# A change to a kernel

A Trainium2 kernel in raw Bass. Each change is traced through the code before it is run; then its result is given, and at the end why.

## The inputs

From the reference program:

~~~python
D_MODEL = 1024
BATCH = 1
SEQ = 1024
DEPTH = 1
HEAD_DIM = 64
MIX_WIDTH = D_MODEL
NSA_HEADS = (MIX_WIDTH // 2) // HEAD_DIM
NSA_KV_GROUPS = 2
NSA_GROUP_SIZE = NSA_HEADS // NSA_KV_GROUPS
NSA_WIDTH = NSA_HEADS * HEAD_DIM
NSA_KV_WIDTH = NSA_KV_GROUPS * HEAD_DIM
CMP_BLOCK = 32
CMP_STRIDE = 16
CMP_HIDDEN = 256
SEL_BLOCK = 64
SEL_TOPK = 16
SEL_FORCE = 1e4
WINDOW = 512
Q_BLOCK = 128
RWKV_HEADS = (MIX_WIDTH - NSA_WIDTH) // HEAD_DIM
RWKV_WIDTH = RWKV_HEADS * HEAD_DIM
DECAY_LORA = 64
AAA_LORA = 64
GATE_LORA = 128
RWKV_GN_EPS = 64e-5
D_FF = 2816
MEM_TOKENS = 256
MEM_HEADS = 4
MEM_HEAD_DIM = D_MODEL // MEM_HEADS
ROPE_THETA = 10000.0
NORM_EPS = 1e-6
NEG_INF = -1e30
NSA_SPLITS = (NSA_WIDTH,) + (NSA_KV_WIDTH,) * 6 + (3 * NSA_HEADS,)
RWKV_SPLITS = (RWKV_WIDTH,) * 3 + (DECAY_LORA, AAA_LORA, GATE_LORA)
NSA_COLS = sum(NSA_SPLITS)
RWKV_COLS = sum(RWKV_SPLITS)
IN_COLS = NSA_COLS + RWKV_COLS
kernel_name = 'hybrid_nsa_rwkv7_macaron_block'
~~~

The reference program's inputs, by name, type and shape:

~~~text
x: float32 [1, 1024, 1024]
mem: float32 [1, 256, 1024]
ffn1_pre_g: float32 [1, 1024]
ffn1_w_gate: float32 [1, 1024, 2816]
ffn1_w_up: float32 [1, 1024, 2816]
ffn1_w_down: float32 [1, 2816, 1024]
ffn1_post_g: float32 [1, 1024]
mix_pre_g: float32 [1, 1024]
w_in: float32 [1, 1024, 3096]
cmp_pe_k: float32 [1, 32, 64]
cmp_w1_k: float32 [1, 2048, 256]
cmp_w2_k: float32 [1, 256, 64]
cmp_pe_v: float32 [1, 32, 64]
cmp_w1_v: float32 [1, 2048, 256]
cmp_w2_v: float32 [1, 256, 64]
nsa_out_g: float32 [1, 512]
rwkv_mu: float32 [1, 1792]
rwkv_w0: float32 [1, 512]
rwkv_w2: float32 [1, 64, 512]
rwkv_a0: float32 [1, 512]
rwkv_a2: float32 [1, 64, 512]
rwkv_g2: float32 [1, 128, 512]
rwkv_k_k: float32 [1, 512]
rwkv_k_a: float32 [1, 512]
rwkv_r_k: float32 [1, 512]
rwkv_gn_g: float32 [1, 512]
rwkv_gn_b: float32 [1, 512]
w_out: float32 [1, 1024, 1024]
mix_post_g: float32 [1, 1024]
mem_pre_g: float32 [1, 1024]
mem_kv_g: float32 [1, 1024]
mem_wq: float32 [1, 1024, 1024]
mem_wk: float32 [1, 1024, 1024]
mem_wv: float32 [1, 1024, 1024]
mem_wo: float32 [1, 1024, 1024]
mem_post_g: float32 [1, 1024]
ffn2_pre_g: float32 [1, 1024]
ffn2_w_gate: float32 [1, 1024, 2816]
ffn2_w_up: float32 [1, 1024, 2816]
ffn2_w_down: float32 [1, 2816, 1024]
ffn2_post_g: float32 [1, 1024]
~~~

## The kernel

This version passes the check below. Parts that the changes do not touch are left out, as marked.

~~~python
from contextlib import ExitStack, contextmanager, nullcontext
import numpy as np
import concourse.bass as bass
from concourse import mybir
P = 128
F32 = mybir.dt.float32
F32R = mybir.dt.float32r
ALU = mybir.AluOpType
ACT = mybir.ActivationFunctionType
AX_X = mybir.AxisListType.X
D = 1024
T = 1024
KD = D // P
TT = T // P
HALF = 512
NORM_EPS = 1e-6
GROUP_EPS = 64e-5
class Core:
    def __init__(self, nc):
        self.nc, self.taken = nc, []
        self.shared = None
    def sem(self, name):
        self.taken.append(self.nc.alloc_semaphore(name=name))
# ... lines 24 to 26 left out
    def pool_dma_sems(self, name, n):
        return [self.nc.alloc_semaphore(name=f"{name}{i}") for i in range(n)]
# ... lines 29 to 59 left out
        self.taken = []
# ... lines 61 to 64 left out
def ffn_products(core, tag, w_gate, w_up, w_down, kept_dram, hi, lo, y, consts, x_in, x_out, post_gain, first_gain=None, next_gain=None, work=None):
# ... lines 66 to 70 left out
    before, after = first_gain is not None, next_gain is not None
# ... lines 72 to 75 left out
    with core.stage() as ctx:
# ... lines 77 to 99 left out
        g_post, g_next, xn = work[:, 0, :], work[:, 1, :], work[:, 2:4, :]
# ... lines 101 to 108 left out
        split_lo = core.sem(f"{tag}_split_lo")
# ... lines 110 to 165 left out
        def turn_bank(n, t, h):
            bank = (4, 5, 6, 7) if n == 0 else (0, 1, 6, 7)
# ... lines 168 to 171 left out
        def _(sp):
# ... lines 173 to 201 left out
            sp.wait_ge(split_lo, 4)
# ... lines 203 to 206 left out
            sp.wait_ge(split_lo, split_at(1, A22))
# ... lines 208 to 210 left out
            with sp.Fori(2, LAST) as i:
                keep(i - 1, C12)
                sp.wait_ge(split_lo, split_at(i, A22))
# ... lines 214 to 217 left out
            sp.wait_ge(split_lo, split_at(LAST, A22))
# ... lines 219 to 252 left out
        def _(act):
# ... lines 254 to 263 left out
            def x_split(n, dst, src):
                act.wait_ge(summed_x, n)
                nc.scalar.copy(dst, src).then_inc(x_hi, 1)
# ... lines 267 to 313 left out
            def down_split(q, which):
                dst, src = ((d_hi, raw_d), (a_hi, raw_a))[which]
# ... lines 316 to 395 left out
        def _(dve):
            def first_lo(j):
                for k in range(2):
                    dve.wait_ge(split_hi, 2 * j + k + 1)
                    nc.vector.tensor_tensor(w_lo[:, 2 * j + k], w_of(j, k), w_hi[:, 2 * j + k].bitcast(F32),
                                            ALU.subtract).then_inc(split_lo, 1)
# ... lines 402 to 406 left out
            def w_split(i, s):
                dve.wait_ge(split_hi, split_at(i, s))
                nc.vector.tensor_tensor(w_lo[:, SLOT[s]], operand(s), w_hi[:, SLOT[s]].bitcast(F32),
                                        ALU.subtract).then_inc(split_lo, 1)
# ... lines 411 to 418 left out
            def x_sum(dst, a, b, op, wait=None):
                if wait:
                    dve.wait_ge(summed_x, wait)
                nc.vector.tensor_tensor(dst, a, b, op).then_inc(summed_x, 1)
# ... lines 423 to 589 left out
        def _(pe):
# ... lines 591 to 595 left out
            def plain(j, h):
                pe.wait_ge(split_lo, 2 * j + 2)
# ... lines 598 to 605 left out
            def seven(i, first=False):
                for s in range(7):
                    pe.wait_ge(split_lo, split_at(i, s))
# ... lines 609 to 642 left out
            def turn(n, src, t):
# ... lines 644 to 680 left out
            if after:
                for t in range(4, TT):
                    turn(2, xn, t)
# ... lines 684 to 755 left out
def in_order(engine, takes, needs, lag=None):
    lag = lag or {}
    users = {e: [] for e in needs}
    for e, before in needs.items():
        for x in before:
# ... lines 761 to 771 left out
    ready = {eng: {} for eng in ("pe", "dve", "act", "pool", "sp")}
    free, end, plan = dict.fromkeys(ready, 0.0), {}, []
    for e, n in missing.items():
        if not n:
            ready[engine[e]][e] = 0.0
    while any(ready.values()):
        at, eng = min((max(free[g], min(r.values())), g) for g, r in ready.items() if r)
        e = max((x for x, t in ready[eng].items() if t <= at), key=lambda x: rank[x])
        del ready[eng][e]
# ... lines 781 to 783 left out
        for x in users[e]:
            missing[x] -= 1
            if not missing[x]:
                ready[engine[x]][x] = max(end[y] for y in needs[x])
    assert len(plan) == len(needs)
    return plan
def joint_plan():
    engine, takes, needs = {}, {}, {}
    def event(e, eng, us, *after):
        engine[e], takes[e], needs[e] = eng, us, [x for x in after if x]
    for s in range(4 * UNITS):
# ... lines 795 to 798 left out
        event(("max", s), "dve", 0.25 + 1.1 * us + extra, ("score", s), u >= 2 and ("bank", FIRST_FILL[u - 1] - 1))
        event(("exp", s), "act", 0.4 + us + 2 * extra, ("max", s), s and ("exp", s - 1))
        event(("scale", s), "dve", 0.4 + 0.65 * us + extra, ("exp", s), s and ("scale", s - 1))
    for n, (u, f) in enumerate(FILLS):
        m = len(turns(u)[f])
        event(("bank", n), "pe", 0.23 * m, ("scale", last_step(u, f)), n and ("copy", n - 1))
        event(("copy", n), "act" if n % 2 else "dve", 0.1 + 0.25 * m, ("bank", n), n >= 2 and ("values", n - 2))
# ... lines 806 to 814 left out
    for c in range(NCH):
        for n, name in enumerate(PRODUCTS):
# ... lines 817 to 820 left out
            before = {"gram_b": [out_of("var", c - 2)],
# ... lines 822 to 832 left out
            if name[:2] == "tt":
                before = [("rw", c, last), out_of(f"y{lv}")]
            event(("rw", c, name), "pe", 0.92 if name in WIDE else 1.35 if name in ("s", "out") else 0.47, *before)
# ... lines 836 to 849 left out
def attend_and_recur(core, tag, rot_hi, rot_lo, kc_hi_dram, kc_lo_dram, v_tok, vc_dram, gates,
# ... lines 851 to 856 left out
    with core.stage() as ctx:
# ... lines 858 to 877 left out
        t_ps = psum(nc, ctx, f"{tag}_t_ps", [P, 4, P])
        o_ps = psum(nc, ctx, f"{tag}_o_ps", [P, 4, P])
# ... lines 880 to 935 left out
        def bank(j, k):
            return ps[j][:, k, 0:PAIRS * CH].rearrange("p (q c) -> p q c", c=CH)
# ... lines 938 to 946 left out
        def _(sp):
# ... lines 948 to 952 left out
            def load_op(c, which, dst):
                src = ops_dram[which].rearrange("(q p) t -> p q t", p=P)[:, :, chunk(c)]
                sp.dma_start(dst, src).then_inc(ops_in[c % 2], 16)
# ... lines 956 to 959 left out
            for c in range(2):
                for which, dst in enumerate((AR[c][:, :, 0, :], B[c][:], K[c][:], AR[c][:, :, 1, :])):
                    load_op(c, which, dst)
# ... lines 963 to 968 left out
            for dst, src in ((vs, v_tok[0]), (vw, v_tok[1])):
                sp.dma_start(dst[:], src.rearrange("(t p) c -> p t c", p=P)).then_inc(values_in, 16)
# ... lines 971 to 976 left out
            for e in plan:
# ... lines 978 to 980 left out
                if e[0] == "rw" and e[1] + 2 < NCH and e[2] in ("turn_k", "s", "out"):
                    c, j, name = e[1], e[1] % 2, e[2]
                    if name == "turn_k":
                        sp.wait_ge(products[j], through(pn, c, name))
                        for which, dst in enumerate((AR[j][:, :, 0, :], B[j][:], K[j][:])):
                            load_op(c + 2, which, dst)
# ... lines 987 to 1012 left out
        def _(pe):
# ... lines 1014 to 1039 left out
            def turn_probs(n):
# ... lines 1041 to 1044 left out
                for m, (br, blk, col) in enumerate(turns(u)[f]):
                    for h in range(2):
                        src = (sel if br == 1 else win)[:, u % 2, h, col:col + P]
                        mm = nc.tensor.transpose(t_ps[:, 2 * m + h, :], src, ident[:])
                mm.then_inc(flipped, 1)
            def values(n):
# ... lines 1051 to 1059 left out
                for m, (br, blk, col) in enumerate(blocks):
                    val = (vc[:, rows(g)], vs[:, blk, rows(g)], vw[:, blk, rows(g)])[br]
                    for h in range(2):
                        mm = nc.tensor.matmul(o_ps[rows(h), u % 2, :], val, probT[:, n % 2, 2 * m + h, :],
                                              start=(f == 0 and m == 0), stop=(br == 0))
                mm.then_inc(summed, 1)
            def tile_sum(i):
                pe.wait_ge(o_read, 2 * PAIRS * (i + 1))
                for pair in range(PAIRS):
                    mm = nc.tensor.matmul(o_ps[:, 2 + i % 2, :], mean_all[:], o_sq[:, pair, :],
                                          start=(pair == 0), stop=(pair == PAIRS - 1))
                mm.then_inc(tile_summed, 1)
            def recur(c, name):
# ... lines 1073 to 1089 left out
                def turn(k, src):
# ... lines 1091 to 1106 left out
                elif name == "turn_a":
# ... lines 1108 to 1110 left out
                    turn(1, AR[j][:, :, 0, :])
                elif name == "turn_b":
                    dve("gram_l")
                    turn(0, B[j])
                elif name == "turn_k":
                    act("turn_a")
                    turn(1, K[j])
# ... lines 1118 to 1173 left out
            for e in plan:
                if e[0] == "score":
                    score(e[1])
                elif e[0] == "bank":
# ... lines 1178 to 1184 left out
        def copy_probs(eng, copy, n):
# ... lines 1186 to 1189 left out
            copy(probT[:, n % 2, 0:m, :], t_ps[:, 0:m, :]).then_inc(copied[n % 2], 1)
# ... lines 1191 to 1196 left out
        def _(act):
# ... lines 1198 to 1206 left out
            def finish(u):
                i, pair = u // PAIRS, u % PAIRS
                act.wait_ge(summed, FIRST_FILL[u + 1])
                nc.scalar.copy(oT[:, pair, of_tile(i)], o_ps[:, u % 2, :]).then_inc(o_read, 1)
                if i and pair == 0:
                    act.wait_ge(tile_summed, i)
                nc.scalar.activation(o_sq[:, pair, :], o_ps[:, u % 2, :], ACT.Square).then_inc(o_read, 1)
            def tile_mean(i):
                act.wait_ge(tile_summed, i + 1)
                nc.scalar.activation(o_ms[:, of_tile(i)], o_ps[:, 2 + i % 2, :], ACT.Identity,
                                     bias=eps[:, 0:1]).then_inc(tile_ms, 1)
            def recur(c, name):
                j = c % 2
                act.wait_ge(products[j], through(pn, c, name))
                def copy(dst, src):
                    nc.scalar.copy(dst, src).then_inc(by_act[j], 1)
                if name == "turn_a":
                    copy(AX[j][:, :, 0, :], bank(j, 1))
                elif name == "turn_b":
                    copy(GB[j][:, :, 2, :], bank(j, 0))
                elif name == "turn_k":
                    copy(Ktok[j][:], bank(j, 1))
                elif name == "x":
                    copy(AX[j][:, :, 1, :], bank(j, 0))
                elif name[0] == "y":
                    copy(Y1[j][:], bank(j, 0))
                elif name == "wu":
                    copy(WU[j][:], wide(j, 1))
                elif name == "out":
                    copy(yb[j][:], bank(j, 0))
                else:
                    nc.scalar.activation(y_var[:, :, chunk(c)], bank(j, 0), ACT.Identity, bias=eps[:, 1:2]).then_inc(by_act[j], 1)
            for dst, name in ((m_gram, "m_gram"), (m_low, "m_low"), (m_one, "m_one"), (m_lev, "m_lev"), (eye, "eye"),
                              (mean_pair, "mean_pair"), (mean_all, "mean_all")):
                act.dma_start(dst[:], a[name]).then_inc(masks_in, 16)
            for dst, name in ((causal, "causal"), (window, "window"), (cmp_mask, "cmp"), (row_ok, "row_ok")):
                act.dma_start(dst[:], a[f"mask_{name}"]).then_inc(shapes_in, 16)
            for e in plan:
                if e[0] == "exp":
# ... lines 1246 to 1259 left out
        def _(dve):
# ... lines 1261 to 1273 left out
            def scale(s):
# ... lines 1275 to 1282 left out
                before = s + min(2 * u + (k == 3), 2 * PAIRS)
                dve.wait_ge(weighted, before + 1)
                if i == 0 and k >= 2:
                    nc.vector.tensor_tensor(coef[:, s % 8, 0:1], coef[:, s % 8, 0:1], row_ok[:], ALU.mult).then_inc(weighted, 1)
                    dve.wait_ge(weighted, before + 2)
# ... lines 1288 to 1291 left out
            def recur(c, name):
# ... lines 1293 to 1301 left out
                elif name == "gram_l":
                    op(L[j][:], bank(j, 0), over_pairs(m_low[:]), ALU.mult)
                elif name[:2] == "tt":
                    op(TT0[j][:], bank(j, 0), TT0[j][:], ALU.add)
                elif name[0] == "t":
                    op(T0[j][:], bank(j, 1), T0[j][:], ALU.add)
# ... lines 1308 to 1310 left out
                elif name == "s":
                    if c:
                        dve.wait_ge(products[1 - j], through(pn, c - 1, "out"))
                    nc.vector.tensor_tensor(M[1 - j][:], bank(j, 1), end_decay[:, :, c:c + 1].broadcast_to([P, PAIRS, CH]),
                                            ALU.mult).then_inc(state, 1)
                else:
                    dve.wait_ge(by_act[j], through(an, c, "out"))
                    op(yT[:, :, chunk(c)], yb[j][:], bank(j, 1), ALU.subtract)
# ... lines 1319 to 1359 left out
def wide_order():
    order = [("zw", 0)]
    for p in range(PAIRS):
        order += [("cum", p, 0), ("cum", p, 1)] + ([("zw", p + 1)] if p + 1 < PAIRS else []) + [("turn", p)]
    return order + [("turn", PAIRS), ("turn", PAIRS + 1), ("mturn", 0), ("turn", PAIRS + 2)]
WIDE_ORDER = wide_order()
KINDS, COLS = front_chunks()
def front_plan():
    engine, takes, needs, lag = {}, {}, {}, {}
    at = {kind: c for c, kind in enumerate(KINDS)}
    def event(e, eng, us, *after, late=HOP):
        engine[e], takes[e], needs[e], lag[e] = eng, us, [x for x in after if x], late
    def reader(use):
        return {"zw": ("sg", *use[1:]), "cum": ("dec", *use[1:]), "turn": ("tcopy", *use[1:]), "mturn": ("mlo", 0)}[use[0]]
    def room(use):
        n = WIDE_ORDER.index(use)
        return n and reader(WIDE_ORDER[n - 1])
    def used(c):
        kind, n = KINDS[c]
        return {"cmp": ("spread", n), "rot": ("rlo", n), "val": ("turn", PAIRS + n), "mixers": ("turn", PAIRS + 2)}[kind]
    for c, (kind, p) in enumerate(KINDS):
# ... lines 1381 to 1383 left out
        if c >= PROJECTED:
            event(("mm", c, 1), "pe", 3.0, ("w_lo", c), ("mm", c - 1, 1), ("evac", c - 2), ("mlo", 0), ("mlo", 1))
            event(("evac", c), "act", 0.45, ("mm", c, 1), ("evac", c - 1), ("hid", 1))
            if p == KD - 1:
                event(("store_mem", c), "sp", 0.2, ("evac", c), late=4.0)
            continue
        event(("mm", c, 0), "pe", 5.5, ("w_lo", c), c and ("mm", c - 1, 1), c >= 2 and ("mix" if c - 2 < MIXED else "evac", c - 2))
# ... lines 1391 to 1396 left out
        event(("evac", c), "act", 2.4 if kind == "mixers" else 1.2, ("mm", c, 1), c and ("evac", c - 1), room_for,
              *([("norm", PAIRS - 1, 1), ("cum", PAIRS - 1, 1)] if c == MIXED + 2 else []))
        if c < MIXED:
            event(("mix", c), "dve", 1.35, ("evac", c), c and ("mix", c - 1))
    event(("tanh",), "act", 1.9, ("mix", 0))
    event(("sig_g",), "act", 2.4, ("mix", 1), ("tanh",))
    for p in range(PAIRS):
        q = p and p - 1
        k, r, v = (at[(n, p)] for n in "krv")
        event(("zw", p), "pe", 3.8, ("tanh",), room(("zw", p)))
        event(("sg", p), "act", 2.3, ("zw", p), p and ("cum", q, 1))
        for h in range(2):
            event(("cum", p, h), "pe", 1.9, ("sg", p), room(("cum", p, h)))
# ... lines 1410 to 1417 left out
            event(("bonus", p, h), "dve", 0.75, ("bsum", p, h), ("turn", p), ("mix", v), h and ("bonus", p, 0))
# ... lines 1419 to 1428 left out
    for n in range(PAIRS + 3):
        source = ("mix", at[("v", n)]) if n < PAIRS else ("evac", at[("val", n - PAIRS)] if n < PAIRS + 2 else at[("mixers", 0)])
        event(("turn", n), "pe", 1.0, source, room(("turn", n)))
        event(("tcopy", n), "act", 1.2 if n < PAIRS + 2 else 0.4, ("turn", n), n and ("tcopy", n - 1), 2 <= n < PAIRS + 2 and ("store_v", n - 2))
# ... lines 1433 to 1435 left out
    for t in range(2):
        event(("msq", t), "act", 1.9, ("load_mem",), t and ("msq", 0))
        event(("mxn", t), "dve", 1.5, ("msq", t), t and ("mxn", 0))
        event(("mturn", t), "pe", 1.0, ("mxn", t), ("cfin", 1) if t else room(("mturn", 0)), t and ("cfin", 0))
# ... lines 1440 to 1443 left out
    for s in range(2):
        event(("spread", s), "sp", 0.5, ("evac", MIXED + s), ("gather", 0) if s else ("store_ops", 2), s == 0 and ("res", 2), late=4.5)
# ... lines 1446 to 1452 left out
    for n in range(6):
        event(("swap", n), "sp", 0.5, ("evac", MIXED + 2 + n), *([("rot", n - 2)] if n >= 2 else [("store_ops", 3), ("bsum", 3, 1)]), late=4.0)
# ... lines 1455 to 1459 left out
def project_and_prepare(core, tag, a, hi, lo, consts, gates, end_decay, rot_hi, rot_lo, v_tok, rv_tok, kc_hi_out, kc_lo_out, vc_out,
# ... lines 1461 to 1464 left out
    at = {kind: c for c, kind in enumerate(KINDS)}
# ... lines 1466 to 1468 left out
    with core.stage() as ctx:
# ... lines 1470 to 1493 left out
        dense_ps = psum(nc, ctx, f"{tag}_dense_ps", [P, 2, T])
# ... lines 1495 to 1508 left out
        def s(name):
            return core.sem(f"{tag}_{name}")
# ... lines 1511 to 1551 left out
        def _(sp):
# ... lines 1553 to 1557 left out
            def load_small():
# ... lines 1559 to 1565 left out
                with nc.allow_non_contiguous_dma("vectors per channel"):
                    for n, v in enumerate(("a0", "k_k", "k_a", "r_k", "gn_g", "gn_b")):
                        sp.dma_start(vecs[:, n, :], a[f"rwkv_{v}"].rearrange("(c p) -> p c", p=P)).then_inc(small_in, 16)
            def load_compression():
                for s, name in enumerate("kv"):
                    with nc.allow_non_contiguous_dma("position table per feature"):
# ... lines 1572 to 1575 left out
                with nc.allow_non_contiguous_dma("swapped halves"):
# ... lines 1577 to 1582 left out
            for e in plan:
                if e[0] == "load":
                    load(e[1])
                    if e[1] == 0:
                        with nc.allow_non_contiguous_dma("blend per feature"):
# ... lines 1588 to 1609 left out
                elif e[0] == "store_v":
                    n = e[1]
                    sp.wait_ge(wide_read, use_of(("turn", n)) + 1)
                    dst = rv_tok[:, n * P:(n + 1) * P] if n < PAIRS else v_tok[n - PAIRS]
                    sp.dma_start(dst.rearrange("(t p) c -> p t c", p=P), vt[:, n % 2]).then_inc(v_stored[n % 2], 16)
# ... lines 1615 to 1681 left out
        def _(pe):
            def mm_half(c, h):
# ... lines 1684 to 1691 left out
                for k in range(KD):
                    nc.tensor.matmul(dense_ps[:, b, cols], w_hi[:, b, k, :], hi[:, k, cols], start=(k == 0), stop=False)
                    nc.tensor.matmul(dense_ps[:, b, cols], w_hi[:, b, k, :], lo[:, k, cols], start=False, stop=False)
                    mm = nc.tensor.matmul(dense_ps[:, b, cols], w_lo[:, b, k, :], hi[:, k, cols], start=False, stop=(k == KD - 1))
# ... lines 1696 to 1702 left out
            def mem_product(c):
# ... lines 1704 to 1709 left out
                if KINDS[c][0] == "memk":
                    out, rows = dense_ps[:, b, 0:2 * P], slice(0, 2 * P)
# ... lines 1712 to 1715 left out
                else:
                    for t in range(2):
                        out, rows = dense_ps[:, b, of_tile(t)], of_tile(t)
# ... lines 1719 to 1723 left out
            for e in plan:
# ... lines 1725 to 1757 left out
                elif e[0] == "turn":
# ... lines 1759 to 1816 left out
        def _(act):
            def room_at_home(c):
# ... lines 1819 to 1831 left out
                elif c >= MIXED + 3:
# ... lines 1833 to 1837 left out
                    else:
                        act.wait_ge(wide_mm, use_of(("turn", PAIRS + n)) + 1)
            for e in plan:
# ... lines 1841 to 1846 left out
                elif e[0] == "evac":
# ... lines 1848 to 1850 left out
                    if c < MIXED:
                        act.wait_ge(vec_step, 1)
                        z_chunk = (COLS[c] - 10 * P - 24) // P
                        nc.scalar.activation(home(c), dense_ps[:, c % 2, :], ACT.Copy, scale=mu[:, 1, z_chunk:z_chunk + 1]).then_inc(evacuated, 1)
                    elif KINDS[c][0] == "memk":
                        nc.scalar.copy(home(c), dense_ps[:, c % 2, 0:2 * P]).then_inc(evacuated, 1)
                    elif KINDS[c][0] == "memv":
                        nc.scalar.copy(home(c), dense_ps[:, c % 2, 0:2 * P].rearrange("p (t c) -> p t c", t=2)).then_inc(evacuated, 1)
                    elif KINDS[c][0] == "mixers":
                        nc.scalar.activation(home(c), dense_ps[:, c % 2, :], ACT.Sigmoid).then_inc(evacuated, 1)
                    else:
                        nc.scalar.copy(home(c), dense_ps[:, c % 2, :]).then_inc(evacuated, 1)
# ... lines 1863 to 1905 left out
                elif e[0] == "tcopy":
                    n = e[1]
                    act.wait_ge(wide_mm, use_of(("turn", n)) + 1)
# ... lines 1909 to 1957 left out
        def _(dve):
# ... lines 1959 to 1965 left out
            for e in plan:
# ... lines 1967 to 1972 left out
                elif e[0] == "mix":
# ... lines 1974 to 1976 left out
                    nc.vector.scalar_tensor_tensor(out=home(c)[:, 1:T], in0=dense_ps[:, c % 2, 0:T - 1], scalar=mu[:, 0, z_chunk:z_chunk + 1],
# ... lines 1978 to 2035 left out
                elif e[0] == "bonus":
# ... lines 2037 to 2039 left out
                    dve.wait_ge(wide_mm, use_of(("turn", p)) + 1)
# ... lines 2041 to 2095 left out
def recurrence_tables():
# ... lines 2097 to 2100 left out
    decay = -np.exp(f(-0.5))
# ... lines 2102 to 2120 left out
def tail_plan():
    engine, takes, needs, lag = {}, {}, {}, {}
    def event(e, eng, us, *after, late=HOP):
        engine[e], takes[e], needs[e], lag[e] = eng, us, [x for x in after if x], late
# ... lines 2125 to 2133 left out
    for m in range(3 * KD):
        st, k = m // KD, m % KD
        event(("load_w", m), "sp", 0.5, m >= 2 and ("w_lo", m - 2), m and ("load_w", m - 1), late=3.0)
        event(("w_hi", m), "act", 1.2, ("load_w", m), m and ("w_hi", m - 1), st and ("dense", 4 * st - 1, k, 3))
        event(("w_lo", m), "dve", 1.35, ("w_hi", m), m and ("w_lo", m - 1))
    for n in range(12):
        st, i = n // 4, n % 4
        for k in range(KD):
            ready = [("w_lo", st * KD + k)] if i == 0 else []
            if k == 0 and st == 0:
                ready.append(("mix_lo", i))
            if k == 0 and st == 1 and i % 2 == 0:
                ready += [("split_lo", 0, t) for t in range(2 * i, 2 * i + 4)]
            if st == 2 and i % 2 == 0:
# ... lines 2148 to 2154 stand in the diff
            if st == 0:
                after += [("mix_lo", QUARTERS - 1)] + ([("turn", 0, t - 4)] if t >= 4 else [])
            if st == 1 and i >= 2:
                after += [("turn", 0, x) for x in range(4, TT)]
            if st == 2:
                after += [("score", 15)] + ([("turn", 1, t - 4)] if t >= 4 else [])
            event(("evac", n, b), "dve" if b % 2 else "act", 0.7, ("dense", n, KD - 1, b), *after)
    for r in range(2):
        for t in range(TT):
            n, idx = 8 * r + t // 2, 8 * r + t
            prev = (r, t - 1) if t else (0, TT - 1) if r else None
            two = (r, t - 2) if t >= 2 else (0, TT - 2 + t) if r else None
            event(("load_x", r, t), "sp", 0.5, two and ("stored", *two), two and ("xn", *two), prev and ("load_x", *prev),
                  idx == 0 and ("mix_y", QUARTERS - 1), r and ("stored", 0, t), late=3.0)
            event(("sq_y", r, t), "act", 1.6, ("evac", n, t % 2 * 2), ("evac", n, t % 2 * 2 + 1), prev and ("sq_y", *prev),
                  r and ("turn_p", 31), two and ("scale_y", *two))
            event(("scale_y", r, t), "dve", 2.9, ("sq_y", r, t), ("load_x", r, t), prev and ("scale_y", *prev))
            event(("store_x", r, t), "sp", 0.5, ("scale_y", r, t), prev and ("store_x", *prev))
            event(("stored", r, t), "sp", 0.0, ("store_x", r, t), late=3.0)
            event(("sq_x", r, t), "act", 1.6, ("scale_y", r, t), prev and ("sq_x", *prev), two and ("xn", *two))
            event(("xn", r, t), "dve", 1.4 if r else 0.9, ("sq_x", r, t), prev and ("xn", *prev))
            event(("turn", r, t), "pe", 0.95, ("xn", r, t), prev and ("split_lo", *prev), r and ("exp", 31))
            event(("hi", r, t), "act", 1.3, ("turn", r, t), prev and ("hi", *prev))
            event(("split_lo", r, t), "dve", 1.5, ("hi", r, t), prev and ("split_lo", *prev))
    for s in range(32):
        half, b, i = s // 16, s // 4 % 4, s % 4
        qs = [("evac", 4 + 2 * half + (2 * b + c) // 4, (2 * b + c) % 4) for c in range(2)]
        event(("score", s), "pe", 0.9, s >= 2 and ("exp", s - 2), s == 0 and ("split_lo", 0, TT - 1),
              s and ("score", s - 1), *qs)
        event(("max", s), "dve", 0.55, ("score", s), s and ("max", s - 1))
        event(("exp", s), "act", 0.6, ("max", s), s >= 2 and ("turn_p", s - 2), s and ("exp", s - 1), ("sq_y", 0, TT - 1))
        event(("scale", s), "dve", 0.5, ("exp", s), s and ("scale", s - 1))
        event(("turn_p", s), "pe", 0.25, ("scale", s), s and ("copy_p", s - 1))
        before = s >= 4 and i == 0 and ("values", (s - 4) // 16, (s - 4) // 4 % 4 * 2 + 1)
        event(("copy_p", s), "act", 0.5, ("turn_p", s), before)
    for half in range(2):
        for c in range(8):
            prev = (half, c - 1) if c else (0, 7) if half else None
            event(("values", half, c), "pe", 1.75, ("copy_p", half * 16 + c // 2 * 4 + 3), prev and ("o_lo", *prev))
            event(("o_hi", half, c), "act", 0.65, ("values", half, c), prev and ("o_hi", *prev), ("dense", 5 + 2 * half, KD - 1, 3))
            event(("o_lo", half, c), "dve", 0.75, ("o_hi", half, c), prev and ("o_lo", *prev))
    return in_order(engine, takes, needs, lag)
def memory_tail(core, tag, a, oT, o_ms, yT, y_var, arena, gate_dram, bonus_dram, x1, x2, x3, km, vm, hi, lo, y, consts):
# ... lines 2198 to 2203 left out
    with core.stage() as ctx:
# ... lines 2205 to 2209 left out
        gain = sbuf(nc, ctx, f"{tag}_gain", [P, PAIRS])
        g_pre = sbuf(nc, ctx, f"{tag}_g_pre", [P, KD])
# ... lines 2212 to 2222 left out
        q = y[:].rearrange("p (h a) (c t) -> p h (a c) t", h=2, c=2)
        dense_ps = [psum(nc, ctx, f"{tag}_d{b}_ps", [P, HALF]) for b in range(4)]
        pair_ps = psum(nc, ctx, f"{tag}_pair_ps", [P, 2, HALF])
        t_ps = psum(nc, ctx, f"{tag}_t_ps", [P, HALF])
# ... lines 2227 to 2233 stand in the diff
        hi_split, lo_split, w_used = s("hi_split"), s("lo_split"), s("w_used")
        multiplied = s("multiplied")
        taken = [s("taken_act"), s("taken_dve")]
        x_in = core.sems(f"{tag}_x_in", 2)
# ... lines 2238 to 2245 left out
            return slice(n * QW, (n + 1) * QW)
        def of_tile(t):
            return slice(t * P, (t + 1) * P)
        def half_of(h):
# ... lines 2250 to 2255 stand in the diff
        def _(sp):
            for e in plan:
                if e[0] == "load_mix":
# ... lines 2259 to 2275 stand in the diff
                    if n == 0:
                        sp.wait_ge(mix_step, 3 * QUARTERS)
                        sp.dma_start(rows[:, 0, :], a["mix_post_g"].rearrange("(o n) -> o n", o=1).broadcast_to([P, D])).then_inc(rows_in, 16)
                        sp.dma_start(rows[:, 1, :], a["ffn2_pre_g"].rearrange("(o n) -> o n", o=1).broadcast_to([P, D])).then_inc(rows_in, 16)
                        sp.dma_start(kT, km.rearrange("(c p) t -> p c t", p=P)).then_inc(kv_in, 16)
                        sp.dma_start(v, vm.rearrange("(k p) c -> p k c", p=P)).then_inc(kv_in, 16)
# ... lines 2282 to 2286 left out
                    if n == TT:
                        sp.wait_ge(scaled_y, TT)
                        sp.dma_start(rows[:, 0, :], a["mem_post_g"].rearrange("(o n) -> o n", o=1).broadcast_to([P, D])).then_inc(gains2_in, 16)
# ... lines 2290 to 2297 left out
        def _(pe):
            def dense(n, k, b):
                st, i = n // 4, n % 4
                if b == 0:
                    if i == 0:
                        pe.wait_ge(lo_split, st * KD + k + 1)
                    if k == 0 and st == 0:
                        pe.wait_ge(mix_lo, 2 * (i + 1))
                    if k == 0 and st == 1 and i % 2 == 0:
# ... lines 2307 to 2314 stand in the diff
                else:
# ... lines 2316 to 2322 stand in the diff
                elif b == 3 and i == 3 and st < 2:
                    mm.then_inc(w_used, 1)
            def turn(r, t):
                n = TT * r + t
# ... lines 2327 to 2332 stand in the diff
                    mm = nc.tensor.transpose(pair_ps[:, k // 4, k % 4 * P:(k % 4 + 1) * P], y_of(r, t)[:, k * P:(k + 1) * P], ident[:])
                mm.then_inc(turned, 1)
            def score(st):
                half, b, i = st // 16, st // 4 % 4, st % 4
                if st == 0:
                    pe.wait_ge(lo_done, 2 * TT)
                    pe.wait_ge(kv_in, 32)
                if st >= 2:
                    pe.wait_ge(exped, st - 1)
                for c in range(2):
                    chunk = 2 * b + c
                    if i == 0:
                        taken_through(pe, 4 + 2 * half + chunk // 4, chunk % 4)
                    mm = nc.tensor.matmul(pair_ps[:, st % 2, 0:MT], q[:, half, chunk, of_tile(i)], kT[:, chunk, :],
                                          start=(c == 0), stop=(c == 1))
                mm.then_inc(scored, 1)
            def turn_p(st):
# ... lines 2350 to 2352 left out
                for c in range(2):
                    mm = nc.tensor.transpose(t_ps[:, of_tile(c)], prob[:, st % 2, of_tile(c)], ident[:])
                mm.then_inc(flipped, 1)
            def values(half, c):
# ... lines 2357 to 2359 left out
                for kt in range(2):
                    mm = nc.tensor.matmul(o_ps[:], v[:, kt, of_tile(c)], probT[:, kt, :], start=(kt == 0), stop=(kt == 1))
                mm.then_inc(valued, 1)
            for e in plan:
                if e[0] == "dense":
                    dense(*e[1:])
                elif e[0] == "turn":
                    turn(*e[1:])
# ... lines 2368 to 2373 left out
        def take(eng, copy, n, b):
            st, i, t = n // 4, n % 4, 2 * (n % 4) + b // 2
            eng.wait_ge(multiplied, 4 * n + b + 1)
            if st == 0:
# ... lines 2378 to 2381 left out
                dst = y_of(0, t)[:, half_of(b % 2)]
            elif st == 1:
                if i == 2:
                    eng.wait_ge(turned, TT)
                dst = q[:, i // 2, i % 2 * 4 + b, :]
            else:
                if i == 0:
                    eng.wait_ge(scored, 16)
# ... lines 2390 to 2396 stand in the diff
                nc.scalar.activation(out, src, ACT.Square, accum_out=stats[:, 0, total, n % 2:n % 2 + 1]).then_inc(summed, 1)
                act.wait_ge(summed, n + 1)
                nc.scalar.activation(stats[:, 1, total, n % 2:n % 2 + 1], stats[:, 0, total, n % 2:n % 2 + 1], ACT.Sqrt,
                                     bias=eps[:, 0:1], scale=1.0 / D).then_inc(rooted, 1)
            for e in plan:
# ... lines 2402 to 2412 left out
                elif e[0] == "w_hi":
                    m = e[1]
                    st, k = m // KD, m % KD
                    act.wait_ge(raw_in[m % 2], 16 * (m // 2 + 1))
                    if st:
                        if k == KD - 1:
                            act.wait_ge(multiplied, 16 * st)
# ... lines 2420 to 2426 stand in the diff
                elif e[0] == "evac" and e[2] % 2 == 0:
                    take(act, nc.scalar.copy, e[1], e[2])
                elif e[0] == "sq_y":
                    r, t = e[1], e[2]
                    n, p = TT * r + t, 8 * r + t // 2
                    taken_through(act, p, t % 2 * 2)
                    taken_through(act, p, t % 2 * 2 + 1)
# ... lines 2434 to 2445 left out
                elif e[0] == "hi":
                    r, t = e[1], e[2]
                    act.wait_ge(turned, TT * r + t + 1)
                    for h in range(2):
                        nc.scalar.copy(hi[:, 4 * h:4 * h + 4, of_tile(t)], pair_ps[:, h, :].rearrange("p (c t) -> p c t", c=4)).then_inc(hi_done, 1)
                elif e[0] == "exp":
# ... lines 2452 to 2455 left out
                    nc.scalar.activation(prob[:, st % 2, :], pair_ps[:, st % 2, 0:MT], ACT.Exp, bias=bias[:, st % 2:st % 2 + 1],
                                         scale=SCALE, accum_out=den[:, st % 2:st % 2 + 1]).then_inc(exped, 1)
                elif e[0] == "copy_p":
# ... lines 2459 to 2462 left out
                    nc.scalar.copy(probT[:, :, of_tile(st % 4)], t_ps[:, 0:MT].rearrange("p (c t) -> p c t", c=2)).then_inc(copied, 1)
                elif e[0] == "o_hi":
                    half, c = e[1], e[2]
                    act.wait_ge(valued, 8 * half + c + 1)
                    nc.scalar.copy(hi[:, c, half_of(half)], o_ps[:]).then_inc(o_hi, 1)
        @block.vector
        def _(dve):
            def inverse(total, rooted, inverses, n):
                dve.wait_ge(rooted, n + 1)
                nc.vector.reciprocal(stats[:, 2, total, n % 2:n % 2 + 1], stats[:, 1, total, n % 2:n % 2 + 1]).then_inc(inverses, 1)
                dve.wait_ge(inverses, n + 1)
            for e in plan:
# ... lines 2475 to 2481 stand in the diff
                                                       in1=o_ms[:, quarter(n)], op0=ALU.mult, op1=ALU.mult).then_inc(mixed_o, 1)
                elif e[0] == "mix_y":
                    n = e[1]
                    dve.wait_ge(y_root, n + 1)
# ... lines 2486 to 2497 left out
                        nc.vector.tensor_tensor(lo[:, chunks, quarter(n)], src[:, :, quarter(n)], hi[:, chunks, quarter(n)].bitcast(F32),
                                                ALU.subtract).then_inc(mix_lo, 1)
                elif e[0] == "w_lo":
                    m = e[1]
# ... lines 2502 to 2507 stand in the diff
                        nc.vector.tensor_tensor(w_lo[:, k, :], raw[:, m % 2, :], w_hi[:, k, :].bitcast(F32), ALU.subtract).then_inc(lo_split, 1)
                elif e[0] == "evac" and e[2] % 2:
                    take(dve, nc.vector.tensor_copy, e[1], e[2])
                elif e[0] == "scale_y":
                    r, t = e[1], e[2]
                    n = TT * r + t
                    if n == 0:
                        dve.wait_ge(rows_in, 32)
                    if n == TT:
                        dve.wait_ge(gains2_in, 16)
# ... lines 2518 to 2523 left out
                elif e[0] == "xn":
# ... lines 2525 to 2532 left out
                elif e[0] == "split_lo":
                    r, t = e[1], e[2]
                    n = TT * r + t
                    for h in range(2):
                        dve.wait_ge(hi_done, 2 * n + h + 1)
                        at = (slice(None), slice(4 * h, 4 * h + 4), of_tile(t))
                        nc.vector.tensor_tensor(lo[at], pair_ps[:, h, :].rearrange("p (c t) -> p c t", c=4), hi[at].bitcast(F32),
                                                ALU.subtract).then_inc(lo_done, 1)
                elif e[0] == "max":
                    st = e[1]
                    dve.wait_ge(scored, st + 1)
                    nc.vector.tensor_reduce(top[:, st % 2:st % 2 + 1], pair_ps[:, st % 2, 0:MT], AX_X, ALU.max).then_inc(topped, 1)
# ... lines 2545 to 2552 left out
                elif e[0] == "o_lo":
                    half, c = e[1], e[2]
                    dve.wait_ge(o_hi, 8 * half + c + 1)
                    nc.vector.tensor_tensor(lo[:, c, half_of(half)], o_ps[:], hi[:, c, half_of(half)].bitcast(F32), ALU.subtract).then_inc(o_lo, 1)
def block_kernel(nc, a, out):
# ... lines 2558 to 2560 left out
    x0, mem, dst = f["x"], f["mem"], out[0]
# ... lines 2562 to 2576 left out
    with ExitStack() as ctx:
        consts = make_consts(core, ctx, f["ident_"])
        def ffn(n, hi, lo, y, x_in, x_out, **gains):
            ffn_products(core, f"f{n}", f[f"ffn{n}_w_gate"], f[f"ffn{n}_w_up"], f[f"ffn{n}_w_down"], act, hi, lo, y, consts,
                         x_in, x_out, f[f"ffn{n}_post_g"], **gains)
        with ExitStack() as mixer:
# ... lines 2583 to 2604 left out
            ffn(2, hi, lo, y, x3, dst, work=arena[:, 0:4, :])
_INS = ['x', 'mem',
        'ffn1_pre_g', 'ffn1_w_gate', 'ffn1_w_up', 'ffn1_w_down', 'ffn1_post_g',
        'mix_pre_g', 'w_in', 'cmp_pe_k', 'cmp_w1_k', 'cmp_w2_k', 'cmp_pe_v', 'cmp_w1_v', 'cmp_w2_v', 'nsa_out_g',
        'rwkv_mu', 'rwkv_w0', 'rwkv_w2', 'rwkv_a0', 'rwkv_a2', 'rwkv_g2', 'rwkv_k_k', 'rwkv_k_a', 'rwkv_r_k',
        'rwkv_gn_g', 'rwkv_gn_b', 'w_out', 'mix_post_g',
        'mem_pre_g', 'mem_kv_g', 'mem_wq', 'mem_wk', 'mem_wv', 'mem_wo', 'mem_post_g',
# ... lines 2612 to 2626 left out
~~~

## The check

Each version is built for the chip and then run in the instruction-level simulator with its race detector on. The run must end, and the outputs must be finite and agree with the reference within bounds. A version can fail by a data race, a semaphore race, a deadlock, NaN or inf, wrong values, a read of memory that it has not written, or a refusal by the build. The simulator fills memory that was never written with NaN and refuses most reads of bytes that still belong to an earlier tile.

## Change 1, to the kernel above

~~~diff
--- before.py
+++ after.py
@@ -2148,7 +2148,8 @@
                 ready.append(("o_lo", i // 2, k))
             for b in range(4):
                 before = ("dense", n, k, b - 1) if b else ("dense", n, k - 1, 3) if k else ("dense", n - 1, KD - 1, 3) if n else None
-                event(("dense", n, k, b), "pe", 0.68, before, *ready, k == 0 and n and ("evac", n - 1, b))
+                room = k == 0 and n and n != 1 and ("evac", 0 if n == 2 else n - 1, b)
+                event(("dense", n, k, b), "pe", 0.68, before, *ready, room)
         for b in range(4):
             after = [n and ("evac", n - 1, b)]
             t = 2 * i + b // 2
@@ -2227,7 +2228,7 @@
         o_ps = psum(nc, ctx, f"{tag}_o_ps", [P, HALF])
         def s(name):
             return core.sem(f"{tag}_{name}")
-        vectors_in, rows_in, gains2_in, kv_in = s("vectors_in"), s("rows_in"), s("gains2_in"), s("kv_in")
+        gain_in, g_pre_in, rows_in, gains2_in, kv_in = s("gain_in"), s("g_pre_in"), s("rows_in"), s("gains2_in"), s("kv_in")
         mix_in = core.sems(f"{tag}_mix_in", 2)
         o_root, y_root, mixed_o, mix_step, mix_hi, mix_lo = (s(n) for n in ("o_root", "y_root", "mixed_o", "mix_step", "mix_hi", "mix_lo"))
         raw_in = core.sems(f"{tag}_raw_in", 2)
@@ -2250,6 +2251,8 @@
             return slice(h * HALF, (h + 1) * HALF)
         def y_of(r, t):
             return y[:, (4 if r == 0 else 0) + t % 4, :]
+        def bank(n, b):
+            return (pair_ps[:, 0, :], pair_ps[:, 1, :], t_ps[:], o_ps[:])[b] if n == 1 else dense_ps[b][:]
         def taken_through(eng, n, b):
             eng.wait_ge(taken[b % 2], 2 * n + b // 2 + 1)
         @block.sync
@@ -2259,17 +2262,19 @@
                     n = e[1]
                     if n >= 2:
                         sp.wait_ge(mix_step, 3 * (n - 1))
+                    if n == 0:
+                        with nc.allow_non_contiguous_dma("gains per feature"):
+                            sp.dma_start(gain[:], a["nsa_out_g"].rearrange("(c p) -> p c", p=P)).then_inc(gain_in, 16)
                     for dst, src in ((gate, gate_dram), (bonus, bonus_dram)):
                         sp.dma_start(dst[:, n % 2], src.rearrange("(q p) t -> p q t", p=P)[:, :, quarter(n)]).then_inc(mix_in[n % 2], 16)
-                    if n == 0:
-                        with nc.allow_non_contiguous_dma("gains per feature"):
-                            sp.dma_start(gain[:], a["nsa_out_g"].rearrange("(c p) -> p c", p=P)).then_inc(vectors_in, 16)
-                            sp.dma_start(g_pre[:], a["mem_pre_g"].rearrange("(c p) -> p c", p=P)).then_inc(vectors_in, 16)
                 elif e[0] == "load_w":
                     m = e[1]
                     if m >= 2:
                         sp.wait_ge(lo_split, m - 1)
                     sp.dma_start(raw[:, m % 2, :], weights[m // KD][m % KD * P:(m % KD + 1) * P, :]).then_inc(raw_in[m % 2], 16)
+                    if m == 2:
+                        with nc.allow_non_contiguous_dma("gains per feature"):
+                            sp.dma_start(g_pre[:], a["mem_pre_g"].rearrange("(c p) -> p c", p=P)).then_inc(g_pre_in, 16)
                 elif e[0] == "load_x":
                     r, t = e[1], e[2]
                     n = TT * r + t
@@ -2307,8 +2312,8 @@
                         pe.wait_ge(lo_done, 2 * (2 * i + 4))
                     if st == 2 and i % 2 == 0:
                         pe.wait_ge(o_lo, 8 * (i // 2) + k + 1)
-                if k == 0 and n:
-                    taken_through(pe, n - 1, b)
+                if k == 0 and n and n != 1:
+                    taken_through(pe, 0 if n == 2 else n - 1, b)
                 if st == 1:
                     chunk, tokens = (i % 2) * 4 + b, half_of(i // 2)
                     terms = ((w_hi, of_tile(chunk), hi, tokens), (w_hi, of_tile(chunk), lo, tokens), (w_lo, of_tile(chunk), hi, tokens))
@@ -2316,7 +2321,7 @@
                     tokens, cols = of_tile(2 * i + b // 2), half_of(b % 2)
                     terms = ((hi, tokens, w_hi, cols), (hi, tokens, w_lo, cols), (lo, tokens, w_hi, cols))
                 for x_, (lhsT, at, rhs, to) in enumerate(terms):
-                    mm = nc.tensor.matmul(dense_ps[b][:], lhsT[:, k, at], rhs[:, k, to], start=(k == 0 and x_ == 0),
+                    mm = nc.tensor.matmul(bank(n, b), lhsT[:, k, at], rhs[:, k, to], start=(k == 0 and x_ == 0),
                                           stop=(k == KD - 1 and x_ == 2))
                 if k == KD - 1:
                     mm.then_inc(multiplied, 1)
@@ -2327,6 +2332,9 @@
                 pe.wait_ge(normed, n + 1)
                 if n:
                     pe.wait_ge(lo_done, 2 * n)
+                else:
+                    taken_through(pe, 1, 0)
+                    taken_through(pe, 1, 1)
                 if r:
                     pe.wait_ge(exped, 32)
                 for k in range(KD):
@@ -2390,7 +2398,7 @@
                 if t >= 4:
                     eng.wait_ge(turned, TT + t - 3)
                 dst = y_of(1, t)[:, half_of(b % 2)]
-            copy(dst, dense_ps[b][:]).then_inc(taken[b % 2], 1)
+            copy(dst, bank(n, b)).then_inc(taken[b % 2], 1)
         @block.scalar
         def _(act):
             def rms(src, out, total, summed, rooted, n):
@@ -2420,7 +2428,7 @@
                         else:
                             act.wait_ge(w_used, (st - 1) * (KD - 1) + k + 1)
                     if st == 1:
-                        act.wait_ge(vectors_in, 32)
+                        act.wait_ge(g_pre_in, 16)
                         nc.scalar.activation(w_hi[:, k, :], raw[:, m % 2, :], ACT.Copy, scale=g_pre[:, k:k + 1]).then_inc(hi_split, 1)
                     else:
                         nc.scalar.copy(w_hi[:, k, :], raw[:, m % 2, :]).then_inc(hi_split, 1)
@@ -2475,7 +2483,7 @@
                 if e[0] == "mix_o":
                     n = e[1]
                     if n == 0:
-                        dve.wait_ge(vectors_in, 32)
+                        dve.wait_ge(gain_in, 16)
                         dve.wait_ge(o_root, 1)
                     for pair in range(PAIRS):
                         nc.vector.scalar_tensor_tensor(out=oT[:, pair, quarter(n)], in0=oT[:, pair, quarter(n)], scalar=gain[:, pair:pair + 1],
@@ -2502,6 +2510,7 @@
                     st, k = m // KD, m % KD
                     dve.wait_ge(hi_split, m + 1)
                     if st == 1:
+                        dve.wait_ge(g_pre_in, 16)
                         nc.vector.scalar_tensor_tensor(out=w_lo[:, k, :], in0=raw[:, m % 2, :], scalar=g_pre[:, k:k + 1],
                                                        in1=w_hi[:, k, :].bitcast(F32), op0=ALU.mult, op1=ALU.subtract).then_inc(lo_split, 1)
                     else:
~~~

### Trace

1. Hunks in order.
- Plan: `room` replaces `k == 0 and n and ("evac", n - 1, b)`. It gives none for n=0 and n=1, `("evac", 0, b)` for n=2, and `("evac", n-1, b)` after that.
- Semaphores: `vectors_in` becomes `gain_in` and `g_pre_in`.
- `bank(n, b)`: n=1 uses pair_ps halves 0 and 1, t_ps and o_ps. Every other n uses dense_ps[b].
- SP: the gain load goes ahead of the first gate/bonus loads, and g_pre loads after weight load m=2.
- PE dense: the waits match `room`, and the output is `bank(n, b)`.
- PE turn: for n=0 it adds `taken_through(pe, 1, 0)` and `taken_through(pe, 1, 1)`.
- take: the source is `bank(n, b)`.
- ACT `w_hi` waits g_pre_in 16. DVE `mix_o` waits gain_in 16. DVE `w_lo` at st==1 adds g_pre_in 16.

2. Are gain and g_pre covered? One DMA increments each semaphore by 16, and both waits are for 16. Gain is issued before any gate load, and g_pre after `raw` m=2. Its first readers are w_hi 8 and w_lo 8. SP load_w 2 waits only on lo_split >= 1, which w_lo 0 supplies from a plain copy without g_pre. No cycle appears. The mix_in counts per slot stay the same, since gain never used mix_in. `w_hi` and `w_lo` each wait directly, so both scalar reads are ordered after the DMA. This part closes.

3. Shapes and space. Each of pair_ps[:, 0, :], pair_ps[:, 1, :], t_ps and o_ps is [P, 512] fp32, 2 KiB, one bank. The PSUM tiles are 4 + 2 + 1 + 1 = 8 banks, unchanged. A group is 8 k-steps of 3 matmuls, with start at k=0, x_=0 and stop at the end. Four groups are open together in four separate banks, and n=1 is in other banks than n=0 and n=2. The Trainium skill, on PSUM, says that `first_mm` clears the whole bank on the written quadrants, so separate banks keep the groups apart. All operands are legal.

4. Bank reuse between dense groups.
- n=0 writes dense_ps and n=1 writes the other four, so no wait is needed on tile content.
- n=2 rewrites dense_ps[b] and waits `taken_through(pe, 0, b)`: b=0 and b=1 need 1, b=2 and b=3 need 2.
- n=3 waits for evac 2: 5, 5, 6, 6. n=4 waits for 7, 7, 8, 8. n=11 waits for 21, 21, 22, 22.
The counts are right if each engine evacuates (0,0), (0,2), (1,0), (1,2) in that order, and likewise for odd b.

5. Does that order still hold? Earlier, dense(1,0,2) needed evac(0,2), which forced evac(0,2) before evac(1,0). Now evac(1,0) depends on evac(0,0), dense(1,7,0) and mix_lo 3, but not on evac(0,2). Both may become ready when mix_lo 3 is late. The pick is `min(..., key=lambda x: rank[x])`, and the rank computation is left out. By time, dense(0,7,2) ends about 21 us before dense(1,7,0), and evac(0,2) also feeds evac(1,2), so a swap looks unlikely. Nothing printed excludes it.

6. Later users of the borrowed banks. score 0 waits `taken_through(pe, 4, 0)` and `taken_through(pe, 4, 1)`, counts 9 and 9. These include evac 1 on both engines (counts 3 and 4). turn_p writes t_ps and values writes o_ps only after scores, so PE has already observed both counts. `turn` of tile 0 is the first other writer of pair_ps. Its new waits are taken[0] >= 3 and taken[1] >= 3, meaning evac(1,0) and evac(1,1). The memory order closes there.

7. Can that wait always be met? PE executes `for e in plan`. taken[0] >= 3 needs ACT's evac(1,0), which waits multiplied >= 5. PE gives that increment in dense(1,7,0). taken[1] >= 3 needs evac(1,1), hence multiplied >= 6 from dense(1,7,1). So turn(0,0) must come after dense(1,7,1) in PE's list. Does the plan ensure this? The event is `event(("turn", r, t), "pe", 0.95, ("xn", r, t), prev and ("split_lo", *prev), r and ("exp", 31))`. For (0,0) that is only xn(0,0). The chain back is sq_x, scale_y, sq_y(0,0), evac(0,0) and evac(0,1), then dense(0,7,0..1) and mix_lo 3, with load_x needing mix_y 3. Nothing in it names n=1. The diff put no edge for the new wait into tail_plan.

8. Where does the planner put turn(0,0)? Dense 0 and dense 1 are 32 steps of 0.68 us each, 21.8 us apiece. After evac 0, the chain takes 0.7 + 1.6 + 2.9 + 1.6 + 0.9 = 7.7 us plus five hops, about 9 us. If mix_lo 3 is ready by the end of dense 0, turn(0,0) becomes ready near step 13 of dense 1. If mix_lo 3 comes 25 us after dense 0 starts, it is ready near 34 us, against a dense 1 end of at least 43.6 us. It escapes dense 1 only if mix_lo 3 is later than roughly 34 us after dense 0 starts. The mix durations are left out, so this is an estimate from the printed operation shapes.

9. Being ready is not being chosen. While dense 1 runs, the next dense step competes. `e = max((x for x, t in ready[eng].items() if t <= at), key=lambda x: rank[x])` picks the greatest rank, which corrects the `min` quoted in step 5; the swap argument there still rests on the unseen rank. Both a critical-path rank and insertion priority would favour dense. But readiness comes from `max(end[y] for y in needs[x])`, with no separate case for a predecessor on the same engine. `tail_plan` gives every event a lag, HOP by default. Lines 781 to 783, which may add the lag to `end`, are left out. If they do, dense(1,k,b+1) is ready only at free plus HOP. A turn ready at or before free is then the only candidate at that moment and is taken between two dense steps.

10. Consequence in that case. PE stops at taken[0] >= 3 with dense(1,7,0) behind it in its own stream. ACT and DVE wait on multiplied 5 and 6. The cycle is PE turn(0,0), evac(1,0), dense(1,7,0), PE. TensorE cannot pass it: the Trainium skill's TensorE page says MATMULs stay in program order and only LDWEIGHTS is pulled ahead. The program would hang.

11. The remaining waits: evac(2,b) has t=4 or 5, so it waits for turned 1 or 2, and dense 3 waits for evac 2. PE must therefore place the turns before dense 3, and the plan carries those edges. evac(1,b) has t=2 or 3 and waits for no turn.

12. Weighing. The memory accesses are covered: the riskiest write, turn(0,0) into pair_ps, is closed by the two `taken_through` lines. Those same lines add a dependency that the static order does not know, and the estimated times put turn(0,0) inside dense 1. The hang depends on unseen planner lines and mix durations, so a pass remains quite possible. A swapped evacuation order is a weaker risk. The forecast is a deadlock on PE.

Verdict before the run: it deadlocks (chance of passing: 45 in 100).

### Result

The version deadlocked.

~~~text
DeadlockException: Deadlock detected!
simulate(): machine quiescent with 19 timeline(s) still parked — deadlock:
  core 0 I-16896: parked on SemWait { wait: SyncWait { sync_type: semaphore, id: 153, ant_name: Some("mt_added"), wait_mode: sem_ge_imm, wait_value: Some(3), wait_reg: None }, receive_overhead_ns: 0 }
  core 0 I-17142: parked on SemWait { wait: SyncWait { sync_type: semaphore, id: 143, ant_name: Some("mt_taken_act"), wait_mode: sem_ge_imm, wait_value: Some(3), wait_reg: None }, receive_overhead_ns: 12 }
  core 0 I-18774: parked on SemWait { wait: SyncWait { sync_type: semaphore, id: 158, ant_name: Some("mt_turned"), wait_mode: sem_ge_imm, wait_value: Some(1), wait_reg: None }, receive_overhead_ns: 8 }
  core 0 I-19395: parked on SemWait { wait: SyncWait { sync_type: semaphore, id: 159, ant_name: Some("mt_hi_done"), wait_mode: sem_ge_imm, wait_value: Some(1), wait_reg: None }, receive_overhead_ns: 7 }
[cut]
~~~

## Trying a fix

Step 7 names the fault: PE's `mt_taken_act` wait for 3 is in turn(0,0), before dense(1,7,0) on PE; `mt_turned` 1 and `mt_hi_done` 1 await that turn. The message is cut. The plan needs evac(1,0) and evac(1,1) before the turn, plus the count order step 5 left open.

~~~diff
--- before.py
+++ after.py
@@ -2152,5 +2152,5 @@
                 event(("dense", n, k, b), "pe", 0.68, before, *ready, room)
         for b in range(4):
-            after = [n and ("evac", n - 1, b)]
+            after = [n and ("evac", n - 1, b), n and b < 2 and ("evac", n - 1, b + 2)]
             t = 2 * i + b // 2
             if st == 0:
@@ -2175,5 +2175,6 @@
             event(("sq_x", r, t), "act", 1.6, ("scale_y", r, t), prev and ("sq_x", *prev), two and ("xn", *two))
             event(("xn", r, t), "dve", 1.4 if r else 0.9, ("sq_x", r, t), prev and ("xn", *prev))
-            event(("turn", r, t), "pe", 0.95, ("xn", r, t), prev and ("split_lo", *prev), r and ("exp", 31))
+            event(("turn", r, t), "pe", 0.95, ("xn", r, t), prev and ("split_lo", *prev), r and ("exp", 31),
+                  *([] if prev else [("evac", 1, 0), ("evac", 1, 1)]))
             event(("hi", r, t), "act", 1.3, ("turn", r, t), prev and ("hi", *prev))
             event(("split_lo", r, t), "dve", 1.5, ("hi", r, t), prev and ("split_lo", *prev))
~~~

Both evacuations now precede turn(0,0) in the plan, so dense(1,7,0) and dense(1,7,1) precede it on PE. Evacuation 1 needs no turn, so no cycle appears. The second edge keeps each `taken` count in order, also between evacuations 1 and 2. The remaining risk is a fault hidden behind the deadlock, or an assumption in left-out lines that the moved events break; the printed waits appear to cover the memory. Chance of passing: 87 in 100.

The patched version passed the check.

The run confirms that the deadlock is gone and the patched version passes; it was not run on a chip. By the code, the `turn` edges cure the fault; the wait that the change added already bars the turn's transposes from starting before evac (1, 1). The `after` edge was not tested alone. The try's "before dense(1,7,0) on PE" is an inference: the printed waits do not show where that step stood. "keeps each `taken` count in order" is false: it orders neighbouring groups, but no need puts evac (n, 0) before evac (n, 2), and that order rests on left-out rank lines.

## Why change 1 failed

The rule is in the code: each engine issues `for e in plan`, and a wait cannot be met by a later instruction of its own stream, nor by one that stands behind a wait for what the stopped stream has yet to give. Unless the plan's needs lead, directly or through other needs, to the producers of an awaited count, nothing printed makes the plan put them first. The Trainium skill's TensorE page adds that matmuls stay in program order, so a chip would hang as well (not run). Before the change, dense groups used only `dense_ps`, so an early turn into `pair_ps` needed no such wait.

The trace in hindsight. The forecast was right, and for the real cause. Step 7 decided it, by comparing the new waits with the needs of turn (0, 0). The runs show neither the exact step that step 8 estimated nor whether the lag of step 9 was the reason.

Step 5 quotes "`min(..., key=lambda x: rank[x])`"; the code has `max`, as step 9 corrects.

Step 10 says "ACT and DVE wait on multiplied 5 and 6". The printed message shows waits for `mt_turned` 1 and `mt_hi_done` 1 instead, likely those two engines, parked before they reached evac (1, 0) and evac (1, 1). PE and ACT then already form a cycle: the turn waits for evac (1, 0), which stands behind the wait for that turn. This holds whether or not dense (1, 7, 0) stood behind the turn on PE, and the need that step 7 found missing is the cause either way.

Steps 5, 8 and 9 rested on left-out rank, lag and duration lines. Step 11's turned 1 or 2 for evac (2, b) also rests on left-out wait lines. The patched version now orders evac (0, 2) before evac (1, 0), the pair of step 5's swap doubt.

To carry over. When a change adds a semaphore wait to an event whose issue order comes from a static planner, check that the planner's needs for that event, directly or through other needs, include the producer of the awaited count.
